# SBUF placement: 128-byte alignment of large buffers in the projection, attention and expert phases, with one routing scratch tile folded into another

A Trainium2 kernel in raw Bass, reviewed for correctness before it was run.

## The reference

~~~python
import math
import jax
import jax.numpy as jnp
from jax import lax
import numpy as np
D_MODEL = 1024
BATCH = 1
SEQ = 1024
DEPTH = 1
HEAD_DIM = 64
BLOCK_Q = 128
NORM_EPS = 1e-6
NEG_INF = -1e30
ATTN_SCALE = HEAD_DIM ** -0.5
SWA_HEADS = 4
SWA_KV_HEADS = 2
SWA_GROUP = SWA_HEADS // SWA_KV_HEADS
SWA_WINDOW = 128
FOX_HEADS = 4
SB_HEADS = 4
DSA_HEADS = 4
IDX_HEADS = 4
IDX_DIM = 64
IDX_SCALE = IDX_DIM ** -0.5
DSA_TOPK_MAX = 256
T5_BUCKETS = 32
T5_MAX_DISTANCE = 128
T5_HEADS = SWA_HEADS + DSA_HEADS
N_BRANCHES = 4
BRANCH_WIDTH = 4 * HEAD_DIM
N_GROUPS = 4
EXPERTS_PER_GROUP = 8
N_EXPERTS = N_GROUPS * EXPERTS_PER_GROUP
EXPERT_FF = 512
TOP_K_IN_GROUP = 2
MOE_BLOCK = 128
IN_SPLITS = (
    SWA_HEADS * HEAD_DIM, SWA_KV_HEADS * HEAD_DIM, SWA_KV_HEADS * HEAD_DIM,
    FOX_HEADS * HEAD_DIM, FOX_HEADS * HEAD_DIM, FOX_HEADS * HEAD_DIM,
    FOX_HEADS,
    SB_HEADS * HEAD_DIM, SB_HEADS * HEAD_DIM, SB_HEADS * HEAD_DIM,
    DSA_HEADS * HEAD_DIM, HEAD_DIM, HEAD_DIM,
    IDX_HEADS * IDX_DIM, IDX_DIM, IDX_HEADS,
    N_BRANCHES * D_MODEL,
)
IN_COLS = sum(IN_SPLITS)
kernel_name = 'hybrid_gated_swa_fox_stickbreak_dsa_hmoe'
def rms_norm(t, g):
    tf = t.astype(jnp.float32)
    tf = tf * lax.rsqrt(jnp.mean(tf * tf, axis=-1, keepdims=True) + NORM_EPS)
    return (tf * g.astype(jnp.float32)).astype(t.dtype)
def t5_bucket(dist):
    n = jnp.maximum(dist, 0)
    max_exact = T5_BUCKETS // 2
    nf = jnp.maximum(n, 1).astype(jnp.float32)
    large = max_exact + (jnp.log(nf / max_exact) / math.log(T5_MAX_DISTANCE / max_exact)
                         * (T5_BUCKETS - max_exact)).astype(jnp.int32)
    large = jnp.minimum(large, T5_BUCKETS - 1)
    return jnp.where(n < max_exact, n, large)
def to_blocks(t):
    b, s = t.shape[:2]
    return jnp.moveaxis(t.reshape((b, s // BLOCK_Q, BLOCK_Q) + t.shape[2:]), 1, 0)
def from_blocks(o):
    nb, b = o.shape[:2]
    return jnp.moveaxis(o, 0, 1).reshape(b, nb * BLOCK_Q, -1)
def sliding_window_attention(q, k, v, sinks, bias_table):
    b, s_len = q.shape[:2]
    nb = s_len // BLOCK_Q
    qb = q.reshape(b, nb, BLOCK_Q, SWA_KV_HEADS, SWA_GROUP, HEAD_DIM)
    def band(t):
        tb = t.reshape(b, nb, BLOCK_Q, SWA_KV_HEADS, HEAD_DIM)
        prev = jnp.concatenate([jnp.zeros_like(tb[:, :1]), tb[:, :-1]], axis=1)
        return jnp.concatenate([prev, tb], axis=2)
    kw, vw = band(k), band(v)
    s = jnp.einsum('bnqkgd,bnskd->bnkgqs', qb, kw).astype(jnp.float32) * ATTN_SCALE
    qi = jnp.arange(BLOCK_Q)[:, None]
    kj = jnp.arange(2 * BLOCK_Q)[None, :]
    dist = BLOCK_Q + qi - kj
    bias = bias_table[t5_bucket(dist)].astype(jnp.float32)
    bias = jnp.transpose(bias, (2, 0, 1)).reshape(SWA_KV_HEADS, SWA_GROUP, BLOCK_Q, 2 * BLOCK_Q)
    kpos = (jnp.arange(nb)[:, None, None] - 1) * BLOCK_Q + kj[None]
    valid = (dist >= 0) & (dist < SWA_WINDOW) & (kpos >= 0)
    s = jnp.where(valid[None, :, None, None], s + bias, NEG_INF)
    sink = sinks.astype(jnp.float32).reshape(1, 1, SWA_KV_HEADS, SWA_GROUP, 1, 1)
    m = jnp.maximum(jnp.max(s, axis=-1, keepdims=True), sink)
    p = jnp.exp(s - m)
    denom = jnp.sum(p, axis=-1, keepdims=True) + jnp.exp(sink - m)
    p = (p / denom).astype(v.dtype)
    o = jnp.einsum('bnkgqs,bnskd->bnqkgd', p, vw)
    return o.reshape(b, s_len, SWA_HEADS * HEAD_DIM)
def forgetting_attention(q, k, v, log_f):
    s_len = q.shape[1]
    c = jnp.cumsum(log_f, axis=1)
    c_keys = jnp.swapaxes(c, 1, 2)
    kpos = jnp.arange(s_len)
    def block(args):
        i, qi, ci = args
        s = jnp.einsum('bqhd,bshd->bhqs', qi, k).astype(jnp.float32) * ATTN_SCALE
        s = s + jnp.swapaxes(ci, 1, 2)[..., None] - c_keys[:, :, None, :]
        qpos = i * BLOCK_Q + jnp.arange(BLOCK_Q)
        s = jnp.where(kpos[None, :] <= qpos[:, None], s, NEG_INF)
        p = jax.nn.softmax(s, axis=-1).astype(v.dtype)
        return jnp.einsum('bhqs,bshd->bqhd', p, v)
    nb = s_len // BLOCK_Q
    out = lax.map(block, (jnp.arange(nb), to_blocks(q), to_blocks(c)))
    return from_blocks(out)
def stick_breaking_attention(q, k, v):
    s_len = q.shape[1]
    kpos = jnp.arange(s_len)
    def block(args):
        i, qi = args
        z = jnp.einsum('bqhd,bshd->bhqs', qi, k).astype(jnp.float32) * ATTN_SCALE
        qpos = i * BLOCK_Q + jnp.arange(BLOCK_Q)
        strict = kpos[None, :] < qpos[:, None]
        log_beta = jax.nn.log_sigmoid(z)
        log_keep = jnp.where(strict, jax.nn.log_sigmoid(-z), 0.0)
        later = lax.cumsum(log_keep, axis=3, reverse=True) - log_keep
        a = jnp.where(strict, jnp.exp(log_beta + later), 0.0).astype(v.dtype)
        return jnp.einsum('bhqs,bshd->bqhd', a, v)
    nb = s_len // BLOCK_Q
    out = lax.map(block, (jnp.arange(nb), to_blocks(q)))
    return from_blocks(out)
def dsa_attention(q, k, v, q_idx, k_idx, w_idx, bias_table):
    s_len = k.shape[1]
    top_k = min(DSA_TOPK_MAX, s_len // 4)
    kpos = jnp.arange(s_len)
    gather = jax.vmap(lambda t, idx: t[idx])
    def block(args):
        i, qi, qii, wi = args
        qpos = i * BLOCK_Q + jnp.arange(BLOCK_Q)
        idx_logits = jnp.einsum('bqhd,bsd->bqhs', qii, k_idx).astype(jnp.float32) * IDX_SCALE
        score = jnp.einsum('bqh,bqhs->bqs', wi.astype(jnp.float32) * IDX_HEADS ** -0.5,
                           jax.nn.relu(idx_logits))
        score = jnp.where(kpos[None, None, :] <= qpos[None, :, None], score, -jnp.inf)
        _, idx = lax.top_k(score, top_k)
        kg = gather(k, idx)
        vg = gather(v, idx)
        s = jnp.einsum('bqhd,bqkd->bhqk', qi, kg).astype(jnp.float32) * ATTN_SCALE
        dist = qpos[None, :, None] - idx
        bias = jnp.moveaxis(bias_table[t5_bucket(dist)], -1, 1).astype(jnp.float32)
        s = jnp.where((dist >= 0)[:, None], s + bias, NEG_INF)
        p = jax.nn.softmax(s, axis=-1).astype(v.dtype)
        return jnp.einsum('bhqk,bqkd->bqhd', p, vg)
    nb = s_len // BLOCK_Q
    out = lax.map(block, (jnp.arange(nb), to_blocks(q), to_blocks(q_idx), to_blocks(w_idx)))
    return from_blocks(out)
def hierarchical_moe(h, w_rg, b_rg, w_re, b_re, w_up, w_down):
    n_tok, d = h.shape
    g_logits = (h @ w_rg).astype(jnp.float32) + b_rg.astype(jnp.float32)
    g_prob = jax.nn.softmax(g_logits, axis=-1)
    grp = jnp.argmax(g_logits, axis=-1).astype(jnp.int32)
    p_grp = jnp.take_along_axis(g_prob, grp[:, None], axis=1)[:, 0]
    e_logits = ((h @ w_re).astype(jnp.float32) + b_re.astype(jnp.float32)).reshape(
        n_tok, N_GROUPS, EXPERTS_PER_GROUP)
    e_in = jnp.take_along_axis(e_logits, grp[:, None, None], axis=1)[:, 0]
    top_p, top_e = lax.top_k(jax.nn.softmax(e_in, axis=-1), TOP_K_IN_GROUP)
    gate = p_grp[:, None] * top_p / jnp.sum(top_p, axis=-1, keepdims=True)
    expert = grp[:, None] * EXPERTS_PER_GROUP + top_e.astype(jnp.int32)
    n_assign = n_tok * TOP_K_IN_GROUP
    flat_e = expert.reshape(-1)
    flat_tok = jnp.repeat(jnp.arange(n_tok, dtype=jnp.int32), TOP_K_IN_GROUP)
    flat_gate = gate.reshape(-1)
    order = jnp.argsort(flat_e)
    se, stok, sgate = flat_e[order], flat_tok[order], flat_gate[order]
    counts = jnp.bincount(flat_e, length=N_EXPERTS).astype(jnp.int32)
    start = jnp.cumsum(counts) - counts
    padded = (counts + MOE_BLOCK - 1) // MOE_BLOCK * MOE_BLOCK
    pend = jnp.cumsum(padded)
    pstart = pend - padded
    pos = pstart[se] + (jnp.arange(n_assign, dtype=jnp.int32) - start[se])
    n_blocks = -(-n_assign // MOE_BLOCK) + N_EXPERTS
    slot_tok = jnp.full((n_blocks * MOE_BLOCK,), n_tok, jnp.int32).at[pos].set(stok)
    blk_expert = jnp.clip(jnp.searchsorted(pend, jnp.arange(n_blocks) * MOE_BLOCK, side='right'),
                          0, N_EXPERTS - 1)
    h_pad = jnp.concatenate([h, jnp.zeros((1, d), h.dtype)], axis=0)
    xb = h_pad[slot_tok].reshape(n_blocks, MOE_BLOCK, d)
    def expert_block(args):
        xi, e = args
        gu = xi @ w_up[e]
        g, u = jnp.split(gu, 2, axis=-1)
        return (jax.nn.silu(g) * u) @ w_down[e]
    yb = lax.map(expert_block, (xb, blk_expert)).reshape(n_blocks * MOE_BLOCK, d)
    contrib = yb[pos] * sgate[:, None].astype(yb.dtype)
    return jnp.zeros((n_tok, d), h.dtype).at[stok].add(contrib)
def setup_inputs(seed: int = 0) -> dict:
    key = jax.random.key(seed)
    ks = jax.random.split(key, 17)
    f32 = jnp.float32
    nrm = lambda k, shp: jax.random.normal(k, shp, f32)
    return {
        'x': nrm(ks[0], (BATCH, SEQ, D_MODEL)),
        'norm_mix_g': 1.0 + 0.02 * nrm(ks[1], (DEPTH, D_MODEL)),
        'w_in': nrm(ks[2], (DEPTH, D_MODEL, IN_COLS)) * D_MODEL ** -0.5,
        'forget_bias': jax.random.uniform(ks[3], (DEPTH, FOX_HEADS), f32, 1.0, 5.0),
        'attn_sinks': 0.5 * nrm(ks[4], (DEPTH, SWA_HEADS)),
        'qk_gain': 1.0 + 0.02 * nrm(ks[5], (DEPTH, 3, 2, HEAD_DIM)),
        'w_branch': nrm(ks[6], (DEPTH, N_BRANCHES, BRANCH_WIDTH, D_MODEL)) * BRANCH_WIDTH ** -0.5,
        'w_out': nrm(ks[7], (DEPTH, D_MODEL, D_MODEL)) * D_MODEL ** -0.5,
        't5_table': 0.5 * nrm(ks[8], (T5_BUCKETS, T5_HEADS)),
        'norm_ffn_g': 1.0 + 0.02 * nrm(ks[9], (DEPTH, D_MODEL)),
        'w_router_group': nrm(ks[10], (DEPTH, D_MODEL, N_GROUPS)) * D_MODEL ** -0.5,
        'b_router_group': 0.01 * nrm(ks[11], (DEPTH, N_GROUPS)),
        'w_router_expert': nrm(ks[12], (DEPTH, D_MODEL, N_EXPERTS)) * D_MODEL ** -0.5,
        'b_router_expert': 0.01 * nrm(ks[13], (DEPTH, N_EXPERTS)),
        'w_expert_up': nrm(ks[14], (DEPTH, N_EXPERTS, D_MODEL, 2 * EXPERT_FF)) * D_MODEL ** -0.5,
        'w_expert_down': nrm(ks[15], (DEPTH, N_EXPERTS, EXPERT_FF, D_MODEL)) * EXPERT_FF ** -0.5,
    }
def reference(x, norm_mix_g, w_in, forget_bias, attn_sinks, qk_gain, w_branch, w_out, t5_table,
              norm_ffn_g, w_router_group, b_router_group, w_router_expert, b_router_expert,
              w_expert_up, w_expert_down):
    b, s = x.shape[:2]
    offsets = np.cumsum(IN_SPLITS)[:-1].tolist()
    for layer in range(DEPTH):
        h = rms_norm(x, norm_mix_g[layer])
        proj = h @ w_in[layer]
        (a_q, a_k, a_v, f_q, f_k, f_v, f_gate, s_q, s_k, s_v,
         d_q, d_k, d_v, i_q, i_k, i_w, gate_cols) = jnp.split(proj, offsets, axis=-1)
        gq = qk_gain[layer]
        heads = lambda t, n: t.reshape(b, s, n, HEAD_DIM)
        o_swa = sliding_window_attention(
            rms_norm(heads(a_q, SWA_HEADS), gq[0, 0]),
            rms_norm(heads(a_k, SWA_KV_HEADS), gq[0, 1]),
            heads(a_v, SWA_KV_HEADS),
            attn_sinks[layer], t5_table[:, :SWA_HEADS])
        log_f = jax.nn.log_sigmoid(f_gate.astype(jnp.float32) + forget_bias[layer].astype(jnp.float32))
        o_fox = forgetting_attention(
            rms_norm(heads(f_q, FOX_HEADS), gq[1, 0]),
            rms_norm(heads(f_k, FOX_HEADS), gq[1, 1]),
            heads(f_v, FOX_HEADS), log_f)
        o_sb = stick_breaking_attention(heads(s_q, SB_HEADS), heads(s_k, SB_HEADS), heads(s_v, SB_HEADS))
        o_dsa = dsa_attention(
            rms_norm(heads(d_q, DSA_HEADS), gq[2, 0]),
            rms_norm(d_k, gq[2, 1]), d_v,
            i_q.reshape(b, s, IDX_HEADS, IDX_DIM), i_k, i_w,
            t5_table[:, SWA_HEADS:])
        g_swa, g_fox, g_sb, g_dsa = jnp.split(jax.nn.sigmoid(gate_cols), N_BRANCHES, axis=-1)
        wb = w_branch[layer]
        merged = (g_swa * (o_swa @ wb[0]) + g_fox * (o_fox @ wb[1])
                  + g_sb * (o_sb @ wb[2]) + g_dsa * (o_dsa @ wb[3]))
        x = x + merged @ w_out[layer]
        h2 = rms_norm(x, norm_ffn_g[layer]).reshape(b * s, D_MODEL)
        y = hierarchical_moe(h2, w_router_group[layer], b_router_group[layer],
                             w_router_expert[layer], b_router_expert[layer],
                             w_expert_up[layer], w_expert_down[layer])
        x = x + y.reshape(b, s, D_MODEL)
    return x
_drawn_inputs = setup_inputs
def setup_inputs(seed=0):
    import zlib
    import numpy as np
    out = dict(_drawn_inputs(seed))
    spreads = {}
    factors = {'attn_sinks': 200.0, 'qk_gain': 4.021, 'b_router_group': 10.437, 'b_router_expert': 3.004}
    for name, (base, spread) in spreads.items():
        noise = np.random.default_rng([zlib.crc32(name.encode()), seed]).standard_normal(out[name].shape)
        drawn = base * np.exp(spread * noise) if base else spread * noise
        out[name] = jnp.asarray(drawn.astype(out[name].dtype))
    for name, factor in factors.items():
        out[name] = (out[name] * factor).astype(out[name].dtype)
    return out
~~~

## The kernel before

This version passed the check below.

Parts that the change does not touch are left out, as marked.

~~~python
from contextlib import ExitStack, contextmanager
import numpy as np
import concourse.bass as bass
from concourse import mybir
ALU = mybir.AluOpType
ACT = mybir.ActivationFunctionType
AX = mybir.AxisListType.X
F32 = mybir.dt.float32
FR = mybir.dt.float32r
BF16 = mybir.dt.bfloat16
I32 = mybir.dt.int32
U32 = mybir.dt.uint32
P = 128
D = 1024
T = 1024
KC = D // P
NT = T // P
HALF = 512
HD = 64
NH = 4
EPS = 1e-6
NEG = -1e30
SCALE = HD ** -0.5
IDX_K, IDX_Q, SWA_Q, SWA_K, FOX_Q, FOX_K, DSA_Q, DSA_K = 0, 1, 3, 5, 6, 8, 10, 12
SB_Q, SB_K = 13, 15
QK_CHUNKS = 17
FG_ROW = IDX_K * P + HD
IW_ROW = 96
V_HEADS, V_COLS = 11, 704
V_ROW = V_HEADS * (HD + 1)
TOPK = 256
BAND = 2 * P
T5_LINE = 384
N_BUCKETS = 32
PICKED = -3e38
UNSEEN = -2e38
GROUPS, PER_GROUP, EXPERTS, FF = 4, 8, 32, 512
MAX_BLOCKS = 48
SLOTS = (MAX_BLOCKS + 4) * P
PAIR, RING, RAW = 2, 4, 12
UP_PAIRS, DOWN_PAIRS = KC // PAIR, FF // P // PAIR
PAIRS = UP_PAIRS + DOWN_PAIRS
FOUND = 4
@contextmanager
def semaphores(nc):
    made = []
    def sem(name):
        made.append(nc.alloc_semaphore(name))
        return made[-1]
    yield sem
    nc.clear_and_free_semaphores(made)
    nc.all_engine_barrier()
def next_address(nc):
    return (nc.sbuf_base + 31) // 32 * 32
def multiply(pe, out, lhs, rhs, after_first=None):
    for k, ((a_hi, a_lo), (b_hi, b_lo)) in enumerate(zip(lhs, rhs)):
        pe.matmul(out, a_hi, b_hi, start=(k == 0), stop=False)
        pe.matmul(out, a_hi, b_lo, start=False, stop=False)
        last = pe.matmul(out, a_lo, b_hi, start=False, stop=(k == len(lhs) - 1))
        if k == 0 and after_first is not None:
            after_first()
    return last
def near_blocks(i):
    return list(range(max(0, i - 1), i + 1))
def all_blocks(i):
    return list(range(i + 1))
def build(nc, a, out):
    def dram(name, shape, dt=F32):
        return nc.dram_tensor(name, shape, dt, kind="Internal").ap()
    qkh = dram("qkh", (QK_CHUNKS * P, T))
    qkl = dram("qkl", (QK_CHUNKS * P, T))
    vtok = dram("vtok", (T, V_ROW))
    gatesT = dram("gatesT", (4 * KC, P, T))
    crow = dram("crow", (2, NH, 4, T))
    t5line = dram("t5line", (2, NH, T5_LINE))
    h2d = dram("h2d", (T, D))
    slots = dram("slots", (SLOTS, 2), I32)
    with ExitStack() as top:
        ident = top.enter_context(nc.sbuf_tensor("ident", [P, P], F32))
        lg = top.enter_context(nc.sbuf_tensor("lg", [P, NT, 36], F32))
        sem = top.enter_context(semaphores(nc))
        ring = WeightRing(nc, sem, next_address(nc))
        landed = [[sem(f"{name}_stored{s}") for s in range(2)] for name in ("x2", "h2")]
        g_stored = [sem(f"gates_stored{s}") for s in range(2)]
        with ExitStack() as mem:
            selm = mem.enter_context(nc.sbuf_tensor("selm", [P, sum(range(3, NT + 1)), P], F32))
            sel_at = {i: sum(range(3, i + 1)) for i in range(2, NT)}
            late = mem.enter_context(ExitStack())
            with ExitStack() as early:
                hT = [early.enter_context(nc.sbuf_tensor(f"hT{n}", [P, KC, T], FR)) for n in ("_hi", "_lo")]
                stream = GateStream(nc, early, early.enter_context(semaphores(nc)))
                project(nc, a, ident, hT, stream, selm, sel_at, qkh, qkl, vtok)
                slots_qk = HeadSlots(nc, late, late.enter_context(semaphores(nc)))
                select_and_gate(nc, a, hT, stream, slots_qk, selm, sel_at, qkh, qkl, gatesT, crow, t5line, g_stored)
            oh_at = next_address(nc)
            oh, ol = [mem.enter_context(nc.sbuf_tensor(f"o{n}", [P, KC, T], FR)) for n in ("_hi", "_lo")]
            mix(nc, a, ident, lg, slots_qk, selm, sel_at, oh_at, oh, ol, qkh, qkl, vtok, crow, gatesT, out, h2d, landed, ring, g_stored)
        ring.add_parts(nc, top)
        eblk = top.enter_context(nc.sbuf_tensor("eblk", [1, MAX_BLOCKS + 2], I32))
        pairs = top.enter_context(nc.sbuf_tensor("pairs", [1, 1], I32))
        route_and_experts(nc, a, ident, lg, eblk, pairs, slots, h2d, out, ring, landed)
class GateStream:
    def __init__(self, nc, c, sem):
        sb = lambda n, s, d=F32: c.enter_context(nc.sbuf_tensor(n, s, d))
        self.raw = [sb(f"gs_raw{s}", [P, KC * P]) for s in range(3)]
        self.wh = [sb(f"gs_wh{s}", [P, KC, P], FR) for s in range(2)]
        self.wl = [sb(f"gs_wl{s}", [P, KC, P], FR) for s in range(2)]
        self.out_parts = [sb(f"gs_out{part}", [P, T], FR) for part in ("_hi", "_lo")]
        self.banks = [c.enter_context(nc.psum_tensor(f"gs_banks{s}", [P, KC, P], F32)) for s in range(2)]
        self.w_loaded = [sem(f"gs_w_loaded{s}") for s in range(3)]
        self.stored = sem("gs_stored")
        self.w_high = sem("gs_w_high")
        self.w_low = sem("gs_w_low")
V_PIECES = 6
GATE_PIECE = V_PIECES + QK_CHUNKS
UNITS = [(i, h) for i in (7, 2, 6, 3, 5, 4) for h in range(NH)]
PICK_PAIRS = ((7, 2), (6, 3), (5, 4))
FIRST_UNIT_CHUNK = 5
EARLY_ROUNDS = (QK_CHUNKS - FIRST_UNIT_CHUNK - 2) + (QK_CHUNKS - FIRST_UNIT_CHUNK - 6)
def project(nc, a, ident, hT, stream, selm, sel_at, qkh, qkl, vtok):
    outs = [t.rearrange("(c p) t -> c p t", p=P) for t in (qkh, qkl)]
    x = a["x"]
    V1 = V_COLS - HALF
    with_one = lambda t, w: t[:, 0:w // HD * (HD + 1)].rearrange("p (h d) -> p h d", d=HD + 1)
    with ExitStack() as c:
        sb = lambda n, s, d=F32: c.enter_context(nc.sbuf_tensor(n, s, d))
        sem = c.enter_context(semaphores(nc))
        raw, wh, wl = stream.raw, stream.wh, stream.wl
        w_loaded, w_high, w_low = stream.w_loaded, stream.w_high, stream.w_low
        xt = [sb(f"pj_x{s}", [P, D]) for s in range(3)]
        g = sb("pj_g", [P, D])
        ss = sb("pj_ss", [P, NT])
        ls = sb("pj_ls", [P, NT])
        rs = sb("pj_rs", [P, NT])
        vh_at = next_address(nc)
        vh = sb("pj_vh", [P, KC, HALF], FR)
        vl = sb("pj_vl", [P, KC, HALF], FR)
        gc = sb("pj_gain", [P, QK_CHUNKS])
        heads_mean = sb("pj_heads_mean", [P, P])
        over_vh = lambda name, n, cols, d=F32: nc.alloc_sbuf_tensor_at(name, [P, cols], d, offset=vh_at + n * HALF * 4)
        sq = [over_vh(f"pj_sq{h}", h, HALF) for h in range(2)]
        sq_lo = [over_vh(f"pj_sq_lo{h}", h, HALF, FR) for h in range(2)]
        sq_hi = [over_vh(f"pj_sq_hi{h}", 2 + h, HALF, FR) for h in range(2)]
        mean_parts = over_vh("pj_mean_parts", 4, P, FR)
        rc = [sb(f"pj_rc{h}", [P, HALF]) for h in range(2)]
        ob = sb("pj_out", [P, T])
        oh, ol = stream.out_parts
        stored = stream.stored
        iq = sb("pj_iq", [P, NH, T], FR)
        ik = sb("pj_ik", [P, 2, T], FR)
        iw = sb("pj_iw", [P, NT, NH])
        later = sb("pj_later", [P, P])
        top8 = [sb(f"pj_top8{s}", [P, 8]) for s in range(2)]
        r = xt[0:2]
        vh1 = iq[:, 0:2, :].rearrange("p a t -> p (a t)")[:, 0:KC * V1].rearrange("p (k n) -> p k n", k=KC)
        vl1 = iq[:, 2:4, :].rearrange("p a t -> p (a t)")[:, 0:KC * V1].rearrange("p (k n) -> p k n", k=KC)
        ps = [[c.enter_context(nc.psum_tensor(f"pj_ps{s}{h}", [P, HALF], F32)) for h in range(2)] for s in range(2)]
        pt = stream.banks
        si = pt[0][:, :, :].rearrange("p k n -> p (k n)")
        nps = [pt[1][:, 4 * h:4 * h + 4, :].rearrange("p k n -> p (k n)") for h in range(2)]
        x_loaded = [sem(f"pj_x_loaded{s}") for s in range(3)]
        g_loaded = sem("pj_g_loaded")
        gain_loaded = sem("pj_gain_loaded")
        gain_done = sem("pj_gain_done")
        consts = sem("pj_consts")
        x_act = sem("pj_x_act")
        x_scaled = sem("pj_x_scaled")
        x_turned = sem("pj_x_turned")
        h_high = sem("pj_h_high")
        h_low = sem("pj_h_low")
        multiplied = [sem(f"pj_multiplied{h}") for h in range(2)]
        evacuated = [sem(f"pj_evacuated{h}") for h in range(2)]
        squared = sem("pj_squared")
        sq_high = sem("pj_sq_high")
        sq_low = sem("pj_sq_low")
        averaged = sem("pj_averaged")
        logged = sem("pj_logged")
        inverted = sem("pj_inverted")
        o_high = sem("pj_o_high")
        o_low = sem("pj_o_low")
        iw_turned = sem("pj_iw_turned")
        iw_done = sem("pj_iw_done")
        idx_loaded = sem("pj_idx_loaded")
        scored = sem("pj_scored")
        rectified = sem("pj_rectified")
        added = sem("pj_added")
        picked = sem("pj_picked")
        ones_set = sem("pj_ones_set")
        v_multiplied = sem("pj_v_multiplied")
        v_evacuated = sem("pj_v_evacuated")
        v_stored = [sem(f"pj_v_stored{s}") for s in range(2)]
        block = c.enter_context(nc.Block())
        normed = lambda k: SWA_Q <= k < SB_Q
        pieces = GATE_PIECE + 2
        flat = lambda t: t.rearrange("p k n -> p (k n)")
        v_stage = [t[:, :].bitcast(F32) for t in (oh, ol)]
        v_bank = lambda n: ps[n // 2 % 2][n % 2]
        def parts_of(p):
            if p >= V_PIECES:
                c = p - V_PIECES
                return flat(wh[c % 2][:, :, :]), flat(wl[c % 2][:, :, :]), raw[p % 3][:, :]
            if p < 4:
                return flat(vh[:, 2 * p:2 * p + 2, :]), flat(vl[:, 2 * p:2 * p + 2, :]), raw[p % 3][:, :]
            j = (p - 4) * 4
            return flat(vh1[:, j:j + 4, :]), flat(vl1[:, j:j + 4, :]), raw[p % 3][:, 0:4 * V1]
        @block.sync
        def _(sp):
            def load_x(t):
                if t >= 3:
                    sp.wait_ge(x_turned, t - 2)
                sp.dma_start(xt[t % 3][:, :], x[t]).then_inc(x_loaded[t % 3], 16)
            def load(p):
                if p >= 3:
                    sp.wait_ge(w_low, p - 2)
                if p < 4:
                    src, n = a["w_v0"][p], 2 * HALF
                elif p < V_PIECES:
                    src, n = a["w_v1"][p - 4], 4 * V1
# ... lines 219 to 295 left out
        def _(act):
# ... lines 297 to 339 left out
            def relu(u):
                W = (UNITS[u][0] + 1) * P
# ... lines 342 to 395 left out
        def _(dve):
# ... lines 397 to 439 left out
            def add(u):
                i, h = UNITS[u]
                W = (i + 1) * P
# ... lines 443 to 591 left out
def select_and_gate(nc, a, hT, stream, slots, selm, sel_at, qkh, qkl, gatesT, crow, t5line, g_stored):
    with ExitStack() as c:
        sb = lambda n, s, d=F32: c.enter_context(nc.sbuf_tensor(n, s, d))
# ... lines 595 to 612 left out
        tp = [c.enter_context(nc.psum_tensor(f"sg_tp{s}", [P, HALF], F32)) for s in range(4)]
# ... lines 614 to 634 left out
        NG = 4 * KC
# ... lines 636 to 843 left out
KINDS = ("sb", "dsa", "swa", "fox")
HEADS = [(kind, h) for kind in KINDS for h in range(NH)]
TILES = {kind: tuple(range(NT)) for kind in KINDS}
TILES["sb"] = tuple(i for n in range(NT // 2) for i in (n, NT - 1 - n))
ATT_UNITS = [(H, i) for H in range(len(HEADS)) for i in TILES[HEADS[H][0]]]
PER_KIND = NH * NT
SLOTS_QK = 4
# ... lines 851 to 858 left out
class HeadSlots:
    def __init__(self, nc, c, sem):
        sb = lambda n, s, d=F32: c.enter_context(nc.sbuf_tensor(n, s, d, side="right"))
# ... lines 862 to 875 left out
    def add(self, nc, c, numbers):
        both = c.enter_context(nc.sbuf_tensor(f"at_qk{numbers[0]}", [P, 2, 4, T], FR, side="right"))
        self.shared.append(both)
        self.shared_at.append(nc.sbuf_top)
        for s in range(2):
            for n, made in enumerate(self.parts.values()):
                made.append(both[:, s, n, :])
        self.q, self.kh, self.kl, self.qc = (self.parts[n] for n in ("q", "kh", "kl", "qc"))
    def zero(self, engine, numbers):
        for s in numbers:
            for t in (self.qc, self.kl):
                engine.memset(t[s][HD:P, :].bitcast(F32), 0.0).then_inc(self.zeroed, 1)
def load_head(sp, slots, H, qkh, qkl, crow):
    kind, h = HEADS[H]
    s = H % SLOTS_QK
    hh = kv_head(kind, h)
    q = [d[q_row(kind) + h * HD:q_row(kind) + (h + 1) * HD, :] for d in (qkh, qkl)]
    k = [d[k_row(kind) + hh * HD:k_row(kind) + (hh + 1) * HD, :] for d in (qkh, qkl)]
    for half in range(2):
        rows = slice(half * HD, (half + 1) * HD)
        sp.dma_start(slots.q[s][rows, :].bitcast(F32), q[half]).then_inc(slots.loaded[s], 16)
        sp.dma_start(slots.kh[s][rows, :].bitcast(F32), k[0]).then_inc(slots.loaded[s], 16)
        if kind != "fox":
            sp.dma_start(slots.kl[s][rows, :].bitcast(F32), k[1]).then_inc(slots.loaded[s], 16)
    if kind == "fox":
        sp.dma_start(slots.qc[s][0:HD, :].bitcast(F32), q[0]).then_inc(slots.loaded[s], 16)
        sp.dma_start(slots.kl[s][0:HD, :].bitcast(F32), k[1]).then_inc(slots.loaded[s], 16)
        sp.dma_start(slots.qc[s][HD:HD + 4, :].bitcast(F32), crow[0, h]).then_inc(slots.loaded[s], 16)
        sp.dma_start(slots.kl[s][HD:HD + 4, :].bitcast(F32), crow[1, h]).then_inc(slots.loaded[s], 16)
def loads_of(H):
    s = H % SLOTS_QK
    return 16 * sum(8 if HEADS[n][0] == "fox" else 6 for n in range(s, H + 1, SLOTS_QK))
def mix(nc, a, ident, lg, slots, selm, sel_at, oh_at, oh, ol, qkh, qkl, vtok, crow, gatesT, out, h2d, landed, ring, gates_stored):
    kind_of = lambda u: HEADS[ATT_UNITS[u][0]][0]
    keys = lambda u: (near_blocks if kind_of(u) == "swa" else all_blocks)(ATT_UNITS[u][1])
    N = len(ATT_UNITS)
    groups, first_group, key_end, o_group = [], [], [], {}
    def add_o_group(u, w):
        H, i = ATT_UNITS[w]
        order = TILES[HEADS[H][0]]
        if H % 2 == 1 and all(later // 4 != i // 4 for later in order[order.index(i) + 1:]):
            o_group[H // 2, i // 4] = len(groups)
            groups.append((u, None, (H // 2, i // 4, w)))
    for u in range(N):
        first_group.append(len(groups))
        groups += [(u, b, min(4, len(keys(u)) - b)) for b in range(0, len(keys(u)), 4)]
        key_end.append(len(groups))
        if u >= 4:
            add_o_group(u, u - 4)
    first_group.append(len(groups))
    add_o_group(N - 1, N - 1)
    first_of_kind = [first_group[n * PER_KIND] for n in range(len(KINDS))]
    branch = {"swa": 0, "fox": 1, "sb": 2, "dsa": 3}
    ORDER = [branch[kind] for kind in KINDS]
    NB = len(ORDER)
    NP = KC * NB
    x_in = a["x"]
    tiles = lambda t: t.rearrange("(t p) d -> t p d", p=P)
    with ExitStack() as c:
        sb = lambda n, s, d=F32: c.enter_context(nc.sbuf_tensor(n, s, d))
        sem = c.enter_context(semaphores(nc))
        slots.add(nc, c, (2, 3))
        over = lambda n, s, at, d=F32: nc.alloc_sbuf_tensor_at(n, s, d, offset=at)
        x_at = next_address(nc)
        x = [sb(f"at_x{s}", [P, T]) for s in range(2)]
        t_at = next_address(nc)
        t = [sb(f"at_t{s}", [P, T]) for s in range(2)]
        keep_at, keep = [], []
        for s in range(2):
            keep_at.append(next_address(nc))
            keep.append(sb(f"at_keep{s}", [P, T + 1]))
        pT_at = next_address(nc)
        pT = [sb(f"at_pT{s}", [P, NT, P]) for s in range(2)]
        o = sb("at_o", [P, NT, P])
        FOUR, THREE = NH * (HD + 1), (NH - 1) * (HD + 1)
        v_at = next_address(nc)
        v_all = sb("at_v", [P, NT * (FOUR + THREE)])
        negmax = [sb(f"at_negmax{s}", [P, 1]) for s in range(4)]
        den = [sb(f"at_den{s}", [P, 1]) for s in range(4)]
        part = [sb(f"at_part{s}", [P, 1]) for s in range(2)]
        rden = [sb(f"at_rden{s}", [P, 1]) for s in range(2)]
        br = sb("or_br", [P, 36])
        gcol = sb("or_gcol", [P, KC])
        ss = sb("or_ss", [P, NT + 1])
        ls = sb("or_ls", [P, NT])
        rs = sb("or_rs", [P, NT])
        s_ps = [c.enter_context(nc.psum_tensor(f"at_sps{s}", [P, T], F32)) for s in range(2)]
        t_all = c.enter_context(nc.psum_tensor("at_tps", [P, 2, 4, P], F32))
        o_all = c.enter_context(nc.psum_tensor("at_ops", [P, 2, HALF], F32))
        t_ps = [t_all[:, s, :, :] for s in range(2)]
        o_ps = [o_all[:, s, :] for s in range(2)]
        v_four = v_all[:, 0:NT * FOUR].rearrange("p (b d) -> p b d", b=NT)
        v_three = v_all[:, NT * FOUR:].rearrange("p (b d) -> p b d", b=NT)
        v_place = {"sb": (v_four, 0), "fox": (v_four, 0), "swa": (v_three, 0), "dsa": (v_three, 2)}
        flat = lambda ap: ap.rearrange("p b n -> p (b n)")
        gt = [flat(selm[:, s * NT:(s + 1) * NT, :]) for s in range(4)]
        ROW = 4 * T
        v_part = [v_all[:, j * T:(j + 1) * T] for j in range(3)]
        tmp = [v_part[2], flat(o[:, :, :])]
        merged = over("mg_sum", [P, KC, T], slots.shared_at[0])
        wide = lambda ap: ap.rearrange("p (k n) -> p k n", k=KC)
        mh = [wide(slots.shared[1][:, 1, s, :]) for s in range(2)]
        ml = [wide(slots.shared[1][:, 1, 2 + s, :]) for s in range(2)]
        class Split:
            def __init__(self, name, high_at, low_at):
                self.raw = over(f"{name}_raw", [P, T], low_at)
                self.high = over(f"{name}_high", [P, T], high_at, FR)
                self.low = over(f"{name}_low", [P, T], low_at, FR)
        wb = [Split("mg_wb0", keep_at[0], keep_at[1]), Split("mg_wb1", slots.t5_at, slots.t5_at + ROW)]
        slot_2 = slots.shared_at[1]
        wo = [Split(f"or_wo{k}", at, at + ROW) for k, at in enumerate((t_at, slot_2, slot_2 + 2 * ROW, x_at, pT_at, v_at))]
        wo += wb
        o_raw = over("mg_o_raw", [P, KC, T], oh_at + KC * ROW)
        second_pair = o_raw[:, 2 * branch["fox"], :].rearrange("p (i n) -> p i n", i=NT)
        place_of = lambda H: second_pair if HEADS[H][0] == "sb" and H // 2 % 2 else o
        place_before = lambda pair: {1: None, 2: 0}.get(pair, pair - 1)
        in_oh = lambda name, n: over(name, [P, D], oh_at + n * ROW)
        xt = [in_oh(f"or_x{s}", s) for s in range(2)]
        x2 = [in_oh(f"or_x2{s}", 2 + s) for s in range(2)]
        h2 = [in_oh(f"or_h2{s}", 4 + s) for s in range(2)]
        junk = in_oh("or_junk", 6)
        wr = over("or_wr", [P, KC, P], oh_at + 7 * ROW)
        hT = [over(f"or_hT{s}", [P, KC, P], oh_at + (8 + s) * ROW) for s in range(2)]
        g = in_oh("or_g", 10)
        assert ring.raw_at[IN_ROUTE[1]] + 2 * ROW <= oh_at
        assert oh_at + 11 * ROW <= ring.raw_at[IN_ROUTE[2]] and ring.raw_at[IN_ROUTE[3]] + 2 * ROW <= oh_at + 2 * KC * ROW
        yp = [t_all[:, :, :, :].rearrange("p s b n -> p (s b n)"), o_all[:, :, :].rearrange("p s n -> p (s n)")]
        tp = s_ps[0]
        lp = [s_ps[1][:, s * HALF:s * HALF + P] for s in range(2)]
        v_loaded = {kind: sem(f"at_v_loaded_{kind}") for kind in KINDS}
        logits = [sem(f"at_logits_{kind}") for kind in KINDS]
        soft = sem("at_soft_sb")
        scanned = sem("at_scanned_sb")
        shaped = [sem(f"at_shaped_{kind}") for kind in KINDS]
        weighed = [sem(f"at_weighed_{kind}") for kind in KINDS]
        turned = [sem(f"at_turned_{kind}") for kind in KINDS]
        copied = [sem(f"at_copied_{kind}") for kind in KINDS]
        summed = [sem(f"at_summed_{kind}") for kind in KINDS]
        finished = [sem(f"at_finished_{kind}") for kind in KINDS]
        dve_chain = sem("at_dve_chain")
        made = sem("at_made")
# ... lines 1017 to 1046 left out
        LAST = NT - 1
# ... lines 1048 to 1068 left out
        def o_parts(g):
            pair, half, _ = groups[g][2]
            H = 2 * pair
# ... lines 1072 to 1161 left out
        def _(act):
            def soften(u):
                W = len(keys(u)) * P
# ... lines 1165 to 1262 left out
        def _(dve):
# ... lines 1264 to 1266 left out
            def shape(u):
                H, i = ATT_UNITS[u]
                kind, h = HEADS[H]
                W = len(keys(u)) * P
                S, X = s_ps[u % 2], x[u % 2]
# ... lines 1272 to 1310 left out
            def finish(u):
                H, i = ATT_UNITS[u]
                kind, h = HEADS[H]
                O = o_ps[u % 2]
# ... lines 1315 to 1420 left out
        def _(pe):
            def score(u):
# ... lines 1423 to 1429 left out
                W = len(keys(u)) * P
# ... lines 1431 to 1564 left out
                        route(LAST - 1, 0, KC, LAST)
                    if h == 1 and k == 5:
                        turn_x2(LAST, 0, KC // 2, NT)
            turn_x2(LAST, KC // 2, KC, NT + 1)
            route(LAST, 0, KC // 2, NT)
            route(LAST, KC // 2, KC, NT + 1)
class WeightRing:
    ORDER = (2, 3, 0, 1, 6, 7, 8, 9, 4, 5, 10, 11)
    def __init__(self, nc, sem, base):
        size = PAIR * D * 4
        self.raw_at = {g: base + n * size for n, g in enumerate(self.ORDER)}
        self.raw = [nc.alloc_sbuf_tensor_at(f"ex_raw{g}", [P, PAIR, D], F32, offset=self.raw_at[g]) for g in range(RAW)]
        self.base, self.end = base, base + RAW * size
        self.w_loaded = [sem(f"ex_w_loaded{g}") for g in range(RAW)]
        self.w_high = sem("ex_w_high")
        self.w_low = sem("ex_w_low")
        self.used = sem("ex_used")
    def add_parts(self, nc, c):
        sb = lambda n, s, d=F32: c.enter_context(nc.sbuf_tensor(n, s, d))
        assert next_address(nc) == self.base
        sb("ex_raw_place", [P, (self.end - self.base) // 4])
        self.wh = [sb(f"ex_wh{r}", [P, PAIR, D], FR) for r in range(RING)]
        self.wl = [sb(f"ex_wl{r}", [P, PAIR, D], FR) for r in range(RING)]
FIRST = 2
IN_ROUTE = (2, 3, 4, 5)
def load_pair(sp, a, ring, slot, e, j):
    view = a["w_expert_up" if j < UP_PAIRS else "w_expert_down"].rearrange("e (k p) f -> e p k f", p=P)
    k = (j if j < UP_PAIRS else j - UP_PAIRS) * PAIR
    src = view[e] if isinstance(e, int) else view[bass.ds(e, 1)].rearrange("a p k f -> p (a k) f")
    sp.dma_start(ring.raw[slot][:, :, :], src[:, k:k + PAIR, :]).then_inc(ring.w_loaded[slot], 16)
def split_high(act, ring, slot, r):
    act.activation(ring.wh[r][:, :, :], ring.raw[slot][:, :, :], ACT.Copy).then_inc(ring.w_high, 1)
def split_low(dve, ring, slot, r):
    dve.tensor_tensor(ring.wl[r][:, :, :], ring.raw[slot][:, :, :], ring.wh[r][:, :, :].bitcast(F32),
                      ALU.subtract).then_inc(ring.w_low, 1)
def route_and_experts(nc, a, ident, lg, eblk, pairs, slots, h2d, out, ring, landed):
    with ExitStack() as c:
        sb = lambda n, s, d=F32: c.enter_context(nc.sbuf_tensor(n, s, d))
        sem = c.enter_context(semaphores(nc))
        E8 = [P, NT, PER_GROUP]
        rank4 = sb("rt_rank4", [P, GROUPS])
        rank8 = sb("rt_rank8", [P, PER_GROUP])
        gs = sb("rt_gs", [P, NT, GROUPS])
        gsc = sb("rt_gsc", [P, NT, GROUPS])
        goh = sb("rt_goh", [P, NT, GROUPS])
        m0 = sb("rt_m0", [P, NT, 1])
        m1 = sb("rt_m1", [P, NT, 1])
        m2 = sb("rt_m2", [P, NT, 1])
        peak = sb("rt_peak", [P, NT, 1])
        gsum = sb("rt_gsum", [P, NT, 1])
        pg = sb("rt_pg", [P, NT, 1])
        ein = sb("rt_ein", E8)
        esc = sb("rt_esc", E8)
        eoh = [sb(f"rt_eoh{k}", E8) for k in range(2)]
        ratio = sb("rt_ratio", [P, NT, 1])
        rsum = sb("rt_rsum", [P, NT, 1])
        rinv = sb("rt_rinv", [P, NT, 1])
        full = sb("rt_full", [P, 2, NT, EXPERTS], BF16)
        ones = sb("rt_ones", [P, P], BF16)
        before = sb("rt_before", [P, P], BF16)
        steps = sb("rt_steps", [P, NT])
        count = sb("rt_count", [P, EXPERTS])
        nblk = sb("rt_nblk", [P, EXPERTS])
        bend = sb("rt_bend", [P, EXPERTS])
        base = sb("rt_base", [P, EXPERTS])
        posf = sb("rt_posf", [P, 2, NT])
        shifted = sb("rt_shifted", [P, 2, NT])
        found = sb("rt_found", [P, FOUND], I32)
        gate_part = sb("rt_gate_part", [P, 2, NT, 3], BF16)
        chosen = sb("rt_chosen", [P, 2, 2, NT])
        gate_found = sb("rt_gate_found", [P, 2])
        pos = sb("rt_pos", [P, 2, NT], I32)
        entry = sb("rt_entry", [P, 2, NT, 2], I32)
        spot = sb("rt_spot", [P, P], BF16)
        number = sb("rt_number", [P, NT, 2], BF16)
        bcol = sb("rt_bcol", [P, 1])
        stride = sb("rt_stride", [P, EXPERTS])
        own = sb("rt_own", [P, 1])
        first = sb("rt_first", [P, EXPERTS])
        to_end = sb("rt_to_end", [P, EXPERTS])
        bcmp = sb("rt_bcmp", [P, EXPERTS])
        ebcol = sb("rt_ebcol", [P, 1])
        half = sb("rt_half", [1, 1])
        halfc = sb("rt_halfc", [1, MAX_BLOCKS // 2])
        evens = sb("rt_evens", [1, MAX_BLOCKS // 2])
        empty = sb("rt_empty", [P, SLOTS // P, 2], I32)
        FC = FF // P
        wh, wl = ring.wh, ring.wl
        w_loaded, w_high, w_low, used = ring.w_loaded, ring.w_high, ring.w_low, ring.used
        ids_x = [sb(f"ex_ids_x{s}", [P, 2], I32) for s in range(2)]
        ids_o = [sb(f"ex_ids_o{s}", [P, 2], I32) for s in range(2)]
        xg = [sb(f"ex_xg{s}", [P, D]) for s in range(2)]
        xa = [sb(f"ex_xa{s}", [P, D]) for s in range(2)]
        xh = [sb(f"ex_xh{s}", [P, KC, P], FR) for s in range(2)]
        xl = [sb(f"ex_xl{s}", [P, KC, P], FR) for s in range(2)]
        gl = sb("ex_gl", [P, FF])
        act_ = sb("ex_act", [P, FF])
        ah = sb("ex_ah", [P, FC, P], FR)
        al = sb("ex_al", [P, FC, P], FR)
        xp = c.enter_context(nc.psum_tensor("ex_xp", [P, KC, P], F32))
        gp = c.enter_context(nc.psum_tensor("ex_gp", [P, FF], F32))
        upp = c.enter_context(nc.psum_tensor("ex_upp", [P, FF], F32))
        ap_ = c.enter_context(nc.psum_tensor("ex_ap", [P, FC, P], F32))
        yp = c.enter_context(nc.psum_tensor("ex_yp", [P, D], F32))
        ids_ps = c.enter_context(nc.psum_tensor("rt_ids", [P, FOUND, 2], F32))
        prod = xa[1][:, 0:2 * NT * EXPERTS].rearrange("p (k t e) -> p k t e", k=2, t=NT)
        by_group = xa[1][:, 512:768].rearrange("p (t q j) -> p t q j", t=NT, q=GROUPS)
        slot = xa[1][:, 768:1024].rearrange("p (t e) -> p t e", t=NT)
        BEYOND = float(1 << 20)
        spots = lambda ap: ap.bitcast(BF16).rearrange("p (t s) -> p t s", t=NT)
        at_spot = {b: spots(tile[:, 0:HALF]) for b, tile in enumerate((xa[0], xa[1], gl, act_))}
        ids_at = {0: ids_ps[:, 0, :], 1: ids_ps[:, 1, :], 2: upp[:, 0:2], 3: ids_ps[:, 3, :]}
        near_at = goh[:, :, :].rearrange("p t g -> p (t g)").rearrange("p (b t) -> p b t", b=FOUND)
        near = {b: near_at[:, b, :] for b in range(FOUND)}
        gate_rest = shifted
        gates_at = ap_[:, 1, 0:6].rearrange("p (b n) -> p b n", b=2)
        cmp = xa[1][:, 512:768].rearrange("p (e t) -> p e t", e=EXPERTS)
        ranks = yp[:, 0:NT * EXPERTS].rearrange("p (t e) -> p t e", t=NT)
        sums = yp[:, HALF:HALF + NT * EXPERTS].rearrange("p (t e) -> p t e", t=NT)
        row = ap_[0:1, 0, :]
        consts = sem("rt_consts")
        zeroed = sem("rt_zeroed")
        d = sem("rt_d")
        e_done = sem("rt_e_done")
        summed_up = sem("rt_summed_up")
        ranked = sem("rt_ranked")
        ids_summed = sem("rt_ids_summed")
        ids_ready = sem("rt_ids_ready")
        measured = sem("rt_measured")
        spotted = sem("rt_spotted")
        gates_summed = sem("rt_gates_summed")
        gates_ready = sem("rt_gates_ready")
        row_made = sem("rt_row_made")
        planned = sem("rt_planned")
        emptied = sem("rt_emptied")
        placed = sem("rt_placed")
        cleared = sem("ex_cleared")
        ids_x_loaded = [sem(f"ex_ids_x_loaded{s}") for s in range(2)]
        ids_o_loaded = [sem(f"ex_ids_o_loaded{s}") for s in range(2)]
        gathered = [sem(f"ex_gathered{s}") for s in range(2)]
        scattered = [sem(f"ex_scattered{s}") for s in range(2)]
        wait_carrier = sem("ex_wait_carrier")
        x_turned = sem("ex_x_turned")
        x_high = sem("ex_x_high")
        x_low = sem("ex_x_low")
        g_made = sem("ex_g_made")
        silu_done = sem("ex_silu_done")
        act_made = sem("ex_act_made")
        a_turned = sem("ex_a_turned")
        a_high = sem("ex_a_high")
        a_low = sem("ex_a_low")
        scaled = sem("ex_scaled")
        last_made = sem("ex_last_made")
        block = c.enter_context(nc.Block())
        sv = slots.rearrange("(b p) a -> b p a", p=P)
        trips = lambda eng: eng.value_load(pairs[0:1, 0:1], min_val=EXPERTS // 2 - 1, max_val=MAX_BLOCKS // 2 - 1)
        position = lambda b, j: (b + 1) * PAIRS + j
        place = lambda s, j: ((s + 1) % 2 * PAIRS + j) % RAW
        SKIPPED = UP_PAIRS
        CONSTS = 16
        marks = {}
        @block.sync
        def _(sp):
            for j in range(UP_PAIRS, PAIRS):
                load_pair(sp, a, ring, PAIRS + j, 0, j)
            for j in range(UP_PAIRS):
                load_pair(sp, a, ring, place(0, j), 1, j)
            sp.wait_ge(planned, 1)
            sp.wait_ge(gathered[0], 16)
            n = trips(sp)
            expert = lambda b: sp.value_load(eblk[0:1, bass.ds(b, 1)], min_val=0, max_val=EXPERTS - 1)
            def step(b, s):
                e = expert(b + 1)
                for j in range(PAIRS):
                    if j == UP_PAIRS:
                        e = expert(b)
                    sp.wait_ge(w_low, position(b, j) - RAW + 1)
                    load_pair(sp, a, ring, place(s, j), e, j)
            with sp.Fori(0, n) as it:
                step(it * 2 + 1, 1)
                step(it * 2 + 2, 0)
            e = expert(n * 2 + 1)
            for j in range(UP_PAIRS, PAIRS):
                sp.wait_ge(w_low, position(n * 2 + 1, j) - RAW + 1)
                load_pair(sp, a, ring, place(1, j), e, j)
        @block.vector
        def _(dve):
# ... lines 1752 to 1761 left out
            QJ = [P, NT, GROUPS, PER_GROUP]
# ... lines 1763 to 1778 left out
            step(dve.tensor_tensor(by_group, e, goh[:, :, :].unsqueeze(3).to_broadcast(QJ), ALU.mult))
            step(dve.tensor_reduce(ein[:, :, :].unsqueeze(3), by_group.rearrange("p t q j -> p t j q"), AX, ALU.add))
            step(dve.tensor_reduce(m1[:, :, :], ein[:, :, :], AX, ALU.max))
            first_max(eoh[0][:, :, :], ein[:, :, :], m1[:, :, :], rank8[:, :], esc[:, :, :], PER_GROUP)
            step(dve.scalar_tensor_tensor(ein[:, :, :], eoh[0][:, :, :], PICKED, ein[:, :, :], ALU.mult, ALU.add))
            step(dve.tensor_reduce(m2[:, :, :], ein[:, :, :], AX, ALU.max))
            first_max(eoh[1][:, :, :], ein[:, :, :], m2[:, :, :], rank8[:, :], esc[:, :, :], PER_GROUP)
            for k in range(2):
                spread(k)
# ... lines 1788 to 1792 left out
            S = [P, EXPERTS, NT]
# ... lines 1794 to 1801 left out
            E = [P, NT, EXPERTS]
# ... lines 1803 to 1807 left out
            def places(b):
# ... lines 1809 to 1817 left out
                if b < 2:
                    step(dve.tensor_tensor(chosen[:, b, :, :], placed[:, :, :], near[b].unsqueeze(1).to_broadcast([P, 2, NT]),
                                           ALU.is_equal))
            def find(b):
# ... lines 1822 to 1855 left out
            gates = entry[:, :, :, 1].bitcast(F32)
            step(dve.tensor_tensor(chosen[:, :, :, :], chosen[:, :, :, :], gates.unsqueeze(1).to_broadcast([P, 2, 2, NT]), ALU.mult))
            step(dve.tensor_tensor(gate_rest[:, :, :], chosen[:, :, 0, :], chosen[:, :, 1, :], ALU.add))
            for m in range(3):
                step(dve.tensor_copy(gate_part[:, :, :, m], gate_rest[:, :, :]))
# ... lines 1861 to 1915 left out
        def _(pool):
            def const(ins):
                ins.then_inc(consts, 1)
            F = dict(allow_small_or_imprecise_dtypes=True)
# ... lines 1920 to 2254 left out
def lay_out(inputs):
# ... lines 2256 to 2270 left out
    for m, (q, k) in enumerate(((SWA_Q, SWA_K), (FOX_Q, FOX_K), (DSA_Q, DSA_K))):
        gain_cols[:, q:q + 2] = np.tile(g[m, 0], 2)[:, None]
        gain_cols[:, k:k + 2 if m == 1 else k + 1] = np.tile(g[m, 1], 2)[:, None]
# ... lines 2274 to 2301 left out
def kernel(**inputs):
# ... lines 2303 to 2306 left out
    a = {n: nc.dram_tensor(f"in_{n}", v.shape, mybir.dt.from_np(v.dtype), kind="ExternalInput").ap()
         for n, v in arrays.items()}
    out = nc.dram_tensor("out_x", (T, D), F32, kind="ExternalOutput").ap()
# ... lines 2310 to 2313 left out
~~~

## The change

The change puts large SBUF buffers on 128-byte boundaries. A helper, `align`, allocates a small filler tensor whenever the next free address is off such a boundary. It is called before `pj_vh`, `pj_iq`, the second `at_keep`, `at_pT` and `ex_xg`. To offset the filler in the tightest phase, the routing tile `rt_chosen` is dropped, and `chosen` becomes a view of `ein`, whose values are no longer needed by then.

~~~diff
--- before.py
+++ after.py
@@ -51,8 +51,12 @@
     nc.clear_and_free_semaphores(made)
     nc.all_engine_barrier()
 def next_address(nc):
     return (nc.sbuf_base + 31) // 32 * 32
+def align(nc, c, name):
+    gap = -next_address(nc) % 128
+    if gap:
+        c.enter_context(nc.sbuf_tensor(name, [P, gap // 4], F32))
 def multiply(pe, out, lhs, rhs, after_first=None):
     for k, ((a_hi, a_lo), (b_hi, b_lo)) in enumerate(zip(lhs, rhs)):
         pe.matmul(out, a_hi, b_hi, start=(k == 0), stop=False)
         pe.matmul(out, a_hi, b_lo, start=False, stop=False)
@@ -131,8 +135,9 @@
         g = sb("pj_g", [P, D])
         ss = sb("pj_ss", [P, NT])
         ls = sb("pj_ls", [P, NT])
         rs = sb("pj_rs", [P, NT])
+        align(nc, c, "pj_gap0")
         vh_at = next_address(nc)
         vh = sb("pj_vh", [P, KC, HALF], FR)
         vl = sb("pj_vl", [P, KC, HALF], FR)
         gc = sb("pj_gain", [P, QK_CHUNKS])
@@ -145,8 +150,9 @@
         rc = [sb(f"pj_rc{h}", [P, HALF]) for h in range(2)]
         ob = sb("pj_out", [P, T])
         oh, ol = stream.out_parts
         stored = stream.stored
+        align(nc, c, "pj_gap1")
         iq = sb("pj_iq", [P, NH, T], FR)
         ik = sb("pj_ik", [P, 2, T], FR)
         iw = sb("pj_iw", [P, NT, NH])
         later = sb("pj_later", [P, P])
@@ -943,8 +949,9 @@
         keep_at, keep = [], []
         for s in range(2):
             keep_at.append(next_address(nc))
             keep.append(sb(f"at_keep{s}", [P, T + 1]))
+            align(nc, c, f"at_gap{s}")
         pT_at = next_address(nc)
         pT = [sb(f"at_pT{s}", [P, NT, P]) for s in range(2)]
         o = sb("at_o", [P, NT, P])
         FOUR, THREE = NH * (HD + 1), (NH - 1) * (HD + 1)
@@ -1630,9 +1637,8 @@
         posf = sb("rt_posf", [P, 2, NT])
         shifted = sb("rt_shifted", [P, 2, NT])
         found = sb("rt_found", [P, FOUND], I32)
         gate_part = sb("rt_gate_part", [P, 2, NT, 3], BF16)
-        chosen = sb("rt_chosen", [P, 2, 2, NT])
         gate_found = sb("rt_gate_found", [P, 2])
         pos = sb("rt_pos", [P, 2, NT], I32)
         entry = sb("rt_entry", [P, 2, NT, 2], I32)
         spot = sb("rt_spot", [P, P], BF16)
@@ -1652,8 +1658,9 @@
         wh, wl = ring.wh, ring.wl
         w_loaded, w_high, w_low, used = ring.w_loaded, ring.w_high, ring.w_low, ring.used
         ids_x = [sb(f"ex_ids_x{s}", [P, 2], I32) for s in range(2)]
         ids_o = [sb(f"ex_ids_o{s}", [P, 2], I32) for s in range(2)]
+        align(nc, c, "ex_gap")
         xg = [sb(f"ex_xg{s}", [P, D]) for s in range(2)]
         xa = [sb(f"ex_xa{s}", [P, D]) for s in range(2)]
         xh = [sb(f"ex_xh{s}", [P, KC, P], FR) for s in range(2)]
         xl = [sb(f"ex_xl{s}", [P, KC, P], FR) for s in range(2)]
@@ -1676,8 +1683,9 @@
         ids_at = {0: ids_ps[:, 0, :], 1: ids_ps[:, 1, :], 2: upp[:, 0:2], 3: ids_ps[:, 3, :]}
         near_at = goh[:, :, :].rearrange("p t g -> p (t g)").rearrange("p (b t) -> p b t", b=FOUND)
         near = {b: near_at[:, b, :] for b in range(FOUND)}
         gate_rest = shifted
+        chosen = ein[:, 0:2 * 2, :].rearrange("p (b k) t -> p b k t", b=2)
         gates_at = ap_[:, 1, 0:6].rearrange("p (b n) -> p b n", b=2)
         cmp = xa[1][:, 512:768].rearrange("p (e t) -> p e t", e=EXPERTS)
         ranks = yp[:, 0:NT * EXPERTS].rearrange("p (t e) -> p t e", t=NT)
         sums = yp[:, HALF:HALF + NT * EXPERTS].rearrange("p (t e) -> p t e", t=NT)
~~~

## The check

The check is the build for the chip, then a run in the instruction-level simulator with its race detector on. The run must end, and the outputs must be finite and agree with the reference within bounds. The ways it can end:

A. it passes
B. a data race: two accesses to the same memory (SBUF, PSUM or DRAM) that nothing orders, a PSUM bank conflict among them
C. a semaphore race: a wait that different increments can meet, or an increment or clear that is not ordered with a wait and can change what the wait sees
D. deadlock or hang: instructions wait on each other for ever, whether the build finds the cycle, the simulator stops, or the run times out
E. NaN or inf turns up in an output or on the way
F. wrong values: finite, but they differ from the reference by more than the check allows
G. a read of memory that was never written or still holds another tile's data, or an access out of bounds
H. the build refuses the kernel: no space, an operand or instruction that the hardware rules do not allow, or a check of the builder such as low-precision accumulation
I. the chip stops the program with an error

## The review, before the run

**Aliasing of `chosen` onto `ein` (new reuse).**
- `ein` is [P, 8, 8] fp32. `ein[:, 0:4, :]` rearranged with `b=2` is [P, 2, 2, 8], exactly the old `[P, 2, 2, NT]`, because PER_GROUP equals NT. The layout is dense and the dtype is the same.
- The last visible read of `ein` is `first_max(eoh[1][:, :, :], ein[:, :, :], m2...)`. The first write of `chosen` is in `places(b)`, which compares `placed` with `near[b]`.
- Placement needs both `eoh` masks, so it comes after both `first_max` calls.
- `near` already lies over `goh`, which was live alongside `ein`. The old code relied on the same point in the program.
- All visible accesses are on the vector engine, and the accesses written out go through `step(...)`. No new cross-engine pair is visible.
- Both halves, b = 0 and b = 1, are written before `chosen[:, :, :, :]` is read. No uninitialised read follows.

**The helper.**
- `next_address` rounds to 32, so the gap is 0, 32, 64 or 96 bytes and `gap // 4` is exact.
- The filler starts at that rounded address, so the next tensor lands on the boundary. Fillers are never read.
- Names are distinct, including `at_gap0` and `at_gap1`.

**Addresses taken by hand.**
- `vh_at` is taken after `align(nc, c, "pj_gap0")`. Every `over_vh` therefore still falls inside `pj_vh`.
- `keep_at[1]` is taken after the first gap, and `pT_at` after the second.
- `Split("mg_wb0", keep_at[0], keep_at[1])` uses the two addresses separately and needs 4096 of each tile's 4100 bytes.
- The `at + ROW` overlays on `t_at`, `x_at` and `pT_at` span pairs with no filler between them.
- `oh_at` and the ring base are fixed before `mix` allocates, so the ring asserts do not move. `add_parts` still finds `next_address(nc) == self.base`, since every filler is released with its stack.

**Space.** The Trainium skill's SBUF page gives about 208 KiB usable per partition, or 212992 bytes. Totals below assume allocation starts at 0.
- Projection: about 204288 bytes before, plus 32 + 32. Safe.
- Experts: 165760 up to `pairs`, 6112 of small tiles and 40960 of large ones made 212832. Now the small tiles are 5984 and the gap is 32, giving 212736. Whatever the starting offset, the gap is at most 96 and 128 bytes were removed, so this phase cannot grow.
- Mix: 84096 below, about 52192 of its own, and at least 73728 on the right, about 210016 in all. The fillers add at most 192: 4100 rounds to 4128, so each gap is 96 when the start is aligned. Slack is about 2976 bytes less the part of `HeadSlots` that is not shown. It should fit.

**Least trusted place.** In `mix`, `pT`, `o`, `v_all` and the small columns move up by as much as 192 bytes.
- `g_stored` outlives `select_and_gate`, so gate stores may still be reading staging memory when `mix` begins. The staging tile and its guard are not shown.
- If staging is `stream.out_parts` (112768 to 120960), `pT[0]`, `pT[1]` and `o` meet the same halves before and after. `v_all` starts above it in both versions (121024, then 121216). No new overlap appears.
- The x2 and h2 stores that `landed` tracks lie at `oh_at` offsets, which are unchanged.

**Semaphores and PSUM.** No wait, increment, bank or trip count changes.

**Numerics.** No instruction changes operands other than by address, so the values are the same.

Chances: A 87%, B 4%, C 0.5%, D 0.5%, E 0.5%, F 2%, G 1.5%, H 3.5%, I 0.5%.

Forecast: A

## The result

The version passed the check. It also gave the right result on a Trainium2 chip.

## An earlier try

An earlier version of this change was refused by the build:

~~~text
AssertionError: ran out of SBUF while allocating tensor ex_al (dt.float32r[128, 4, 128]); need 2048B, have 2016B (base=227328, top=229344)
  line 2318, in kernel: build(nc, a, out)
  line 105, in build: route_and_experts(nc, a, ident, lg, eblk, pairs, slots, h2d, out, ring, landed)
  line 1671, in route_and_experts: al = sb("ex_al", [P, FC, P], FR)
  line 1609, in <lambda>: sb = lambda n, s, d=F32: c.enter_context(nc.sbuf_tensor(n, s, d))
~~~

From that version to this one:

~~~diff
--- before.py
+++ after.py
@@ -1632,19 +1632,18 @@
         steps = sb("rt_steps", [P, NT])
         count = sb("rt_count", [P, EXPERTS])
         nblk = sb("rt_nblk", [P, EXPERTS])
         bend = sb("rt_bend", [P, EXPERTS])
         base = sb("rt_base", [P, EXPERTS])
         posf = sb("rt_posf", [P, 2, NT])
         shifted = sb("rt_shifted", [P, 2, NT])
         found = sb("rt_found", [P, FOUND], I32)
         gate_part = sb("rt_gate_part", [P, 2, NT, 3], BF16)
-        chosen = sb("rt_chosen", [P, 2, 2, NT])
         gate_found = sb("rt_gate_found", [P, 2])
         pos = sb("rt_pos", [P, 2, NT], I32)
         entry = sb("rt_entry", [P, 2, NT, 2], I32)
         spot = sb("rt_spot", [P, P], BF16)
         number = sb("rt_number", [P, NT, 2], BF16)
         bcol = sb("rt_bcol", [P, 1])
         stride = sb("rt_stride", [P, EXPERTS])
         own = sb("rt_own", [P, 1])
         first = sb("rt_first", [P, EXPERTS])
@@ -1679,18 +1678,19 @@
         by_group = xa[1][:, 512:768].rearrange("p (t q j) -> p t q j", t=NT, q=GROUPS)
         slot = xa[1][:, 768:1024].rearrange("p (t e) -> p t e", t=NT)
         BEYOND = float(1 << 20)
         spots = lambda ap: ap.bitcast(BF16).rearrange("p (t s) -> p t s", t=NT)
         at_spot = {b: spots(tile[:, 0:HALF]) for b, tile in enumerate((xa[0], xa[1], gl, act_))}
         ids_at = {0: ids_ps[:, 0, :], 1: ids_ps[:, 1, :], 2: upp[:, 0:2], 3: ids_ps[:, 3, :]}
         near_at = goh[:, :, :].rearrange("p t g -> p (t g)").rearrange("p (b t) -> p b t", b=FOUND)
         near = {b: near_at[:, b, :] for b in range(FOUND)}
         gate_rest = shifted
+        chosen = ein[:, 0:2 * 2, :].rearrange("p (b k) t -> p b k t", b=2)
         gates_at = ap_[:, 1, 0:6].rearrange("p (b n) -> p b n", b=2)
         cmp = xa[1][:, 512:768].rearrange("p (e t) -> p e t", e=EXPERTS)
         ranks = yp[:, 0:NT * EXPERTS].rearrange("p (t e) -> p t e", t=NT)
         sums = yp[:, HALF:HALF + NT * EXPERTS].rearrange("p (t e) -> p t e", t=NT)
         row = ap_[0:1, 0, :]
         consts = sem("rt_consts")
         zeroed = sem("rt_zeroed")
         d = sem("rt_d")
         e_done = sem("rt_e_done")
~~~

## Which parts matter

Each of these was run through the same check:

- the change without its part at lines 135 to 135 (from `vh_at = next_address(nc)`) of the kernel before: passed the check
- the change without its part at lines 149 to 149 (from `iq = sb("pj_iq", [P, NH, T], FR)`) of the kernel before: passed the check

## Why

**Space in the expert phase is what decided between a refused build and a pass.** The earlier try had the fillers but still kept `rt_chosen`. The build stopped at `al = sb("ex_al", [P, FC, P], FR)` with "need 2048B, have 2016B (base=227328, top=229344)". It was 32 bytes short: the tile would have ended at 229376.

`rt_chosen` is [P, 2, 2, 8] fp32, which is 2 × 2 × 8 × 4 = 128 bytes. It was allocated before `align(nc, c, "ex_gap")`. Taking out exactly 128 bytes leaves the address modulo 128 unchanged, so the filler keeps its size and everything after it moves down by 128. `ex_al` then starts at 227200 and ends at 229248, 96 bytes below the top.

A smaller saving could have bought nothing. The printed shapes, each padded to 32 bytes, put the filler at 32 bytes if allocation starts on a 128-byte boundary. Removing a 32-byte tile would then only raise the filler to 64, and `ex_al` would be refused at the same address (not run).

**Space elsewhere.** `build` calls `project` and `mix` before `route_and_experts`. The earlier try reached line 105, so the fillers in those two phases already fitted.

**The alias.** `chosen = ein[:, 0:2 * 2, :].rearrange("p (b k) t -> p b k t", b=2)` has the old tile's shape because `PER_GROUP` equals `NT`; both are 8.
- The printed reads of `ein` end with the second `first_max`.
- Both halves of `chosen` are written in `places(b)`, under `if b < 2`; its calls are left out, but they have to come before the multiply that reads `chosen[:, :, :, :]`.
- These accesses are all on the vector engine and go through `step` or `first_max`. The bodies of both are left out, but the race detector accepted the result.

The choice of host tile mattered. `goh` is also 128 bytes, but `near` lies over it. The `ALU.is_equal` step reads `near[b]` while it writes `chosen[:, b]`, so a view over `goh` would have overwritten operands that were still in use (not run).

**Addresses taken by hand.** `vh_at = next_address(nc)` follows its filler, so the `over_vh` views still lie inside `pj_vh`. In `mix`, each filler follows `at_keep{s}`, so `keep_at[1]` and `pT_at` are read after the move. If `align` had come between `vh_at` and `vh`, the views would have started up to 96 bytes below the tile, over the filler. The last of them still ends well inside `pj_vh`, so even that slip might have gone unseen (not run).

**Parts left out.** The version without `pj_gap0` passes, and so does the version without `pj_gap1`, so either filler can be left out on its own as far as the check goes. This agrees with the Trainium skill's SBUF page, which requires an operand to start only at a multiple of its element size. A 32-byte boundary already gives that for fp32.

**Not settled.** Apart from the kernel before, which has no fillers and passed, no run leaves out the fillers in `mix` or `ex_gap`. No timing is shown, so whether 128-byte alignment makes anything faster is open. The exact guard on gate staging memory at the start of `mix` lies in lines left out; the pass shows only that no race was found.

## On a chip

The version also gave the right result on a Trainium2 chip. Whether the alignment helps speed on the chip rests on nothing shown.

## The review in hindsight

The forecast was right. The step that decided it was "the gap is at most 96 and 128 bytes were removed, so this phase cannot grow", which holds at any starting offset and under any limit that the kernel before had met.

The budget quoted beside it was too generous. The review took 212992 bytes from a rounded figure and started its totals at 0, which made the old expert phase look 160 bytes clear at 212832. The refused build puts `ex_al` at 227328 with the top at 229344. By the review's own tile sizes and its 32-byte gap, allocation starts at 16512, leaving 229344 − 16512 = 212832. On those figures the kernel before had no room to spare. The same correction takes about 160 bytes off the slack the review gave `mix`.

Naming `mix` as the least trusted place was about overlap with gate staging, which was reasonable from the code, and no race was found there. For space the expert phase was the tight one, as the review's own totals also showed.

## What to carry to other kernels

When fillers are added for alignment, total the fullest phase against the limit the allocator itself reports, since a rounded capacity can hide a phase with no room left. A saving placed before an alignment filler counts only in whole alignment steps: 128 bytes removed moved everything after it down by 128. When a scratch tile is folded into another, check the shape, the last read of the host tile and any other view already lying over it.
